# A change to a kernel

A Trainium2 kernel in raw Bass. Each change is traced through the code before it is run; then its result is given, and at the end why.

## The inputs

From the reference program:

~~~python
D_MODEL = 1024
BATCH = 1
SEQ = 256
DEPTH = 1
DEC_BATCH = 1
DEC_SEQ = 64
PAST_LEN = 512
CHUNK = 64
HEAD_DIM = 64
MIX_DIM = D_MODEL
ATT_DIM = MIX_DIM // 2
N_HEADS = ATT_DIM // HEAD_DIM
N_KV_HEADS = max(1, N_HEADS // 4)
Q_PER_KV = N_HEADS // N_KV_HEADS
KV_DIM = N_KV_HEADS * HEAD_DIM
CONV_DIM = MIX_DIM - ATT_DIM
CONV_W = 3
WINDOW = 128
WIN_CHUNKS = WINDOW // CHUNK
IN_DIM = ATT_DIM + 2 * KV_DIM + 3 * CONV_DIM
SPLITS = (ATT_DIM, ATT_DIM + KV_DIM, ATT_DIM + 2 * KV_DIM,
          ATT_DIM + 2 * KV_DIM + CONV_DIM, ATT_DIM + 2 * KV_DIM + 2 * CONV_DIM)
N_EXPERTS = 32
TOP_K = 4
D_FF = D_MODEL
SWIGLU_LIMIT = 7.0
SWIGLU_ALPHA = 1.702
ROW_BLOCK = 128
EPS = 1e-6
NEG = -1e30
kernel_name = 'hybrid_swa_sink_shortconv_moe_stream_step'
_drawn_inputs = setup_inputs
def setup_inputs(seed: int = 0) -> dict:
    key = jax.random.key(seed)
    ks = jax.random.split(key, 19)
    win_cache = min(WINDOW, PAST_LEN)
    def nrm(k, shape, scale=1.0):
        return jax.random.normal(k, shape, jnp.float32) * scale
    return {
        'x_prompt': nrm(ks[0], (BATCH, SEQ, D_MODEL)),
        'x_sample': nrm(ks[1], (DEC_BATCH, DEC_SEQ, D_MODEL)),
        'cache_k': nrm(ks[2], (DEPTH, DEC_BATCH, win_cache, N_KV_HEADS, HEAD_DIM)),
        'cache_v': nrm(ks[3], (DEPTH, DEC_BATCH, win_cache, N_KV_HEADS, HEAD_DIM)),
        'state_conv': nrm(ks[4], (DEPTH, DEC_BATCH, CONV_W - 1, CONV_DIM)),
        'norm1_g': 1.0 + nrm(ks[5], (DEPTH, D_MODEL), 0.1),
        'w_in': nrm(ks[6], (DEPTH, D_MODEL, IN_DIM), D_MODEL ** -0.5),
        'q_norm_g': 1.0 + nrm(ks[7], (DEPTH, HEAD_DIM), 0.1),
        'k_norm_g': 1.0 + nrm(ks[8], (DEPTH, HEAD_DIM), 0.1),
        'sinks': nrm(ks[9], (DEPTH, N_HEADS), 1.0),
        'conv_w': nrm(ks[10], (DEPTH, CONV_W, CONV_DIM), CONV_W ** -0.5),
        'w_out': nrm(ks[11], (DEPTH, MIX_DIM, D_MODEL), MIX_DIM ** -0.5),
        'norm2_g': 1.0 + nrm(ks[12], (DEPTH, D_MODEL), 0.1),
        'w_router': nrm(ks[13], (DEPTH, D_MODEL, N_EXPERTS), D_MODEL ** -0.5),
        'b_router': nrm(ks[14], (DEPTH, N_EXPERTS), 0.01),
        'w_gu': nrm(ks[15], (DEPTH, N_EXPERTS, D_MODEL, 2 * D_FF), D_MODEL ** -0.5),
        'b_gu': nrm(ks[16], (DEPTH, N_EXPERTS, 2 * D_FF), 0.01),
        'w_down': nrm(ks[17], (DEPTH, N_EXPERTS, D_FF, D_MODEL), D_FF ** -0.5),
        'b_down': nrm(ks[18], (DEPTH, N_EXPERTS, D_MODEL), 0.01),
    }
def setup_inputs(seed=0):
    import zlib
    import numpy as np
    out = dict(_drawn_inputs(seed))
    spreads = {}
    factors = {'q_norm_g': 2.719, 'sinks': 8.0, 'b_gu': 8.0, 'b_down': 8.0}
    for name, (base, spread) in spreads.items():
        noise = np.random.default_rng([zlib.crc32(name.encode()), seed]).standard_normal(out[name].shape)
        drawn = base * np.exp(spread * noise) if base else spread * noise
        out[name] = __import__('jax').numpy.asarray(drawn.astype(out[name].dtype))
    for name, factor in factors.items():
        out[name] = (out[name] * factor).astype(out[name].dtype)
    return out
~~~

## The kernel

This version passes the check below. Parts that the changes do not touch are left out, as marked.

~~~python
import itertools
from contextlib import ExitStack
import concourse.bass as bass
from concourse import mybir
ALU = mybir.AluOpType
ACT = mybir.ActivationFunctionType
AX = mybir.AxisListType
F32 = mybir.dt.float32
F32R = mybir.dt.float32r
I32 = mybir.dt.int32
P = 128
CHUNK = 64
HEAD_DIM = 64
# ... lines 14 to 17 left out
CAP = 64
NO_LOGIT = 3.0e38
def hybrid_layer_kernel(nc, x_prompt, x_sample, cache_k, cache_v, state_conv, norm1_g, w_in, q_norm_g,
# ... lines 21 to 23 left out
    SEQ, D = x_prompt.shape[1:]
    DEC = x_sample.shape[1]
# ... lines 26 to 29 left out
    ATT = NH * HEAD_DIM
    CONV = conv_w.shape[2]
    CW = conv_w.shape[1]
    WIN = cache_k.shape[2]
    NE = w_router.shape[2]
    FF = w_down.shape[2]
    KT = D // P
    FT = FF // P
    CT = CONV // P
    TOK = SEQ + DEC
    NT = 3
    TT = [(0, P), (P, P), (2 * P, DEC)]
# ... lines 42 to 45 left out
    MIX = (ATT + CONV) // P
    QKV = ATT + 2 * KV
    PAIRS = NE // 2
# ... lines 49 to 58 left out
    with ctx:
        def sb(name, shape, dt=F32):
            return ctx.enter_context(nc.sbuf_tensor(name, shape, dt))
        class Region:
# ... lines 63 to 67 left out
            def put(self, name, *shape, dt=F32, at=None, rows=P):
                size = 4
                for d in shape:
                    size *= d
                at = self.at if at is None else at
                assert at % 32 == 0 and at + size <= self.size, (self.name, name, at + size)
                self.at = at + -(-size // 32) * 32
                return nc.alloc_sbuf_tensor_at(name, [rows, *shape], dt, offset=self.base + at)
        def sem(name):
            return ctx.enter_context(nc.semaphore(name))
        ps = ctx.enter_context(nc.psum_tensor("ps", [P, 8, 512], F32))
        V_G1, V_CONV, V_QG, V_KG = 0, KT, KT + CW * CT, KT + CW * CT + 1
        V_STATE = V_KG + 1
        V_G2 = V_STATE + (CW - 1) * CT
# ... lines 82 to 96 left out
        work_region = Region("work_region", 39936)
        xT = [work_region.put(f"xT{b}", KT, 2 * CAP) for b in range(2)]
        gu_sb = work_region.put("gu_sb", FLAT)
        b_dn = work_region.put("b_dn", D, rows=NE)
        he = work_region.put("he", FT, 2 * CAP)
        y_hi = work_region.put("y_hi", D, dt=F32R)
        y_lo = work_region.put("y_lo", D, dt=F32R)
        oh = work_region.put("oh", NT, 2, CAP)
        ohg = work_region.put("ohg", NT, 2, CAP)
        ohT = work_region.put("ohT", NT * P, dt=F32R)
        gatesT = work_region.put("gatesT", NT * P, rows=NE)
        ge = work_region.put("ge", FT, 2 * CAP, at=8192)
        ue = work_region.put("ue", FT, 2 * CAP)
        he_last = work_region.put("he_last", FT, 2 * CAP, at=0)
        ohT_last = work_region.put("ohT_last", NT * P, dt=F32R, at=32768)
        v_nat = work_region.put("v_nat", NT, KV, at=0)
        k_out = work_region.put("k_out", 2, KV)
# ... lines 114 to 122 stand in the diff
        probsT = work_region.put("probsT", 2, 512, at=28672)
        qk_sq = work_region.put("qk_sq", 1 + QT, TOK, at=32768)
        junk = work_region.put("junk", D, at=28672)
        hT_short = work_region.put("hT_short", KT, DEC, at=16384)
        hT = work_region.put("hT", KT, P, at=8192)
        junk_h = work_region.put("junk_h", D)
        ident = sb("ident", [P, P])
# ... lines 130 to 135 stand in the diff
        u_last = sb("u_last", [P, 2, CT, CW - 1])
        sink_row = sb("sink_row", [P, NH])
        sink = sb("sink", [P, NH // 2])
        b_rt = sb("b_rt", [P, NE])
        b_guT = sb("b_guT", [P, 2 * FT, NE])
        x = sb("x", [P, NT, D])
        hn = sb("hn", [P, NT, D])
        ckT = sb("ckT", [P, P])
# ... lines 144 to 148 left out
        st = sb("st", [P, 4, NT])
# ... lines 150 to 162 left out
        x_in = [sem(f"x_in{t}") for t in range(2)]
        wqkv_in, wch_in, wb_in, wo_in = sem("wqkv_in"), sem("wch_in"), sem("wb_in"), sem("wo_in")
        first_marked = sem("first_marked")
        b_down_in, sink_in, router_in = sem("b_down_in"), sem("sink_in"), sem("router_in")
        vec_in, bias_in, ck_in, cv_in = (sem(n) for n in ("vec_in", "bias_in", "ck_in", "cv_in"))
        chunk_in = [sem(f"chunk_in{q}") for q in range(RING)]
        chunk_used = sem("chunk_used")
        kv_stored = sem("kv_stored")
        y_stored = sem("y_stored")
        zeroed, consts, eps_set, heads_set = sem("zeroed"), sem("consts"), sem("eps_set"), sem("heads_set")
        router_set, conv_pad = sem("router_set"), sem("conv_pad")
        x_sumsq, x_std, x_rstd, x_scaled = (sem(n) for n in ("x_sumsq", "x_std", "x_rstd", "x_scaled"))
        vec_turned, vec_ready = sem("vec_turned"), sem("vec_ready")
        bias_turned, bias_ready = sem("bias_turned"), sem("bias_ready")
        x_turned, xnT_ready = sem("x_turned"), sem("xnT_ready")
        qk_done, qk_squared, head_ss, head_std, head_rstd, qk_ready = (sem(n) for n in (
            "qk_done", "qk_squared", "head_ss", "head_std", "head_rstd", "qk_ready"))
        v_done, v_ready = sem("v_done"), sem("v_ready")
        u_kept, conv_stored, wo_used = sem("u_kept"), sem("conv_stored"), sem("wo_used")
        bch_done, c_copied, u_ready, cv_step, conv_mixed = (sem(n) for n in (
            "bch_done", "c_copied", "u_ready", "cv_step", "conv_mixed"))
        sink_set, scores_done, smx_step, smx_neg, exp_done, probs_ready = (sem(n) for n in (
            "sink_set", "scores_done", "smx_step", "smx_neg", "exp_done", "probs_ready"))
        probs_turned, probsT_ready, att_done, att_mixed = (sem(n) for n in (
            "probs_turned", "probsT_ready", "att_done", "att_mixed"))
        k_turned, k_out_ready, u_turned, u_out_ready = (sem(n) for n in (
            "k_turned", "k_out_ready", "u_turned", "u_out_ready"))
# ... lines 190 to 195 stand in the diff
        counts_ready = sem("counts_ready")
        rows_moved, round_set = sem("rows_moved"), sem("round_set")
        gates_turned, gatesT_ready = sem("gates_turned"), sem("gatesT_ready")
        oh_ready, ohg_step, ohg_ready, oh_turned, gate_ready, ohT_ready = (sem(n) for n in (
            "oh_ready", "ohg_step", "ohg_ready", "oh_turned", "gate_ready", "ohT_ready"))
        gathered, xT_front, xT_back = sem("gathered"), sem("xT_front"), sem("xT_back")
        hn_padded, x_padded = sem("hn_padded"), sem("x_padded")
        last_in, front_down, front_yh, front_yl, front_added = (sem(n) for n in (
            "last_in", "front_down", "front_yh", "front_yl", "front_added"))
        g_copied, u_copied, gu_turned = sem("g_copied"), sem("u_copied"), sem("gu_turned")
        g_biased, g_ready, u_biased, u_clipped, sig_ready, gs_ready, he_ready = (sem(n) for n in (
            "g_biased", "g_ready", "u_biased", "u_clipped", "sig_ready", "gs_ready", "he_ready"))
        yh_ready, yl_ready = sem("yh_ready"), sem("yl_ready")
        scattered, last_but_one, added, y_ready = (sem(n) for n in ("scattered", "last_but_one", "added", "y_ready"))
# ... lines 210 to 216 left out
        PT = ps[:, 0:2, :]
        AO = ps[:, 2, 0:256]
        KO = ps[:, 2, 256:512].rearrange("p (a n) -> p a n", a=2)
# ... lines 220 to 226 stand in the diff
        TURNED = ps[:, 0:2, :].rearrange("p a (k t) -> p (a k) t", t=P)
        TURNED_SHORT = ps[:, 0, :].rearrange("p (k t) -> p k t", t=DEC)
        TURNED_HALF = [ps[:, bank, :].rearrange("p (k t) -> p k t", t=P) for bank in (1, 0)]
        def gu_banks(j):
            return ps[:, 0:4, :] if j == 0 else ps[:, 4:8, :]
        def by_feature(banks):
            return banks.rearrange("p a n -> p (a n)").rearrange("p (a f c) -> p a f c", a=2, c=2 * CAP)
        def gathered_banks(j):
            first = 4 if j < 2 else 2
            return ps[:, first:first + 2, :].rearrange("p a n -> p (a n)").rearrange("p (k c) -> p k c", c=2 * CAP)
# ... lines 237 to 290 left out
        def _(sp):
# ... lines 292 to 321 left out
            for a, arrived in ((0, chunk_in), (1, None)):
                for n in (ALL - 2, ALL - 1):
                    e, c = ORDER[n]
                    part = slice(a * D, (a + 1) * D)
# ... lines 326 to 329 left out
            sp.dma_start(out_rows[:, :, HALF:D], x[:, 0:2, HALF:D]).then_inc(y_stored, 16)
            sp.wait_ge(added, ADDED_LATE + NT + 3)
            sp.dma_start(y_sample[0][:, HALF:D], x[0:DEC, 2, HALF:D]).then_inc(y_stored, 16)
# ... lines 333 to 344 left out
            sp.wait_ge(kv_stored, 6 * 16)
            sp.wait_ge(conv_stored, 2 * 16)
        @block.gpsimd
        def _(pool):
            pool.memset(ident[:, :], 0.0).then_inc(zeroed, 1)
# ... lines 350 to 355 left out
            pool.iota(row_ids[:, :], pattern=[[1, CAP]], base=1, channel_multiplier=0,
# ... lines 357 to 359 left out
            pool.memset(hn[DEC:P, NT - 1, :], 0.0).then_inc(hn_padded, 1)
# ... lines 361 to 364 left out
            pool.dma_start(rows_of(new_k_sample)[0:roll, :], ck_nat[DEC:WIN, :]).then_inc(kv_stored, 16)
            pool.wait_ge(cv_in, 16)
            pool.dma_start(rows_of(new_v_sample)[0:roll, :], cv_nat[DEC:WIN, :]).then_inc(kv_stored, 16)
# ... lines 368 to 374 stand in the diff
            pool.dma_start(rows_of(new_k_prompt), k_out[:, 0, :]).then_inc(kv_stored, 16)
            pool.dma_start(rows_of(new_k_sample)[roll:WIN, :], k_out[0:DEC, 1, :]).then_inc(kv_stored, 16)
            pool.wait_ge(counts_ready, 2)
            pool.dma_start(b_dn[:, :], b_down[0]).then_inc(b_down_in, 16)
            pool.wait_ge(u_out_ready, 2)
# ... lines 380 to 382 left out
        def _(pe):
            mm = nc.tensor.matmul
            pe.wait_ge(consts, 3)
            for t, (_, n) in enumerate(TT):
# ... lines 387 to 392 left out
                if t == 0:
                    pe.wait_ge(vec_in, 16 * 8)
                    nc.tensor.transpose(ps[:, B_VEC, 0:NV], vec_rows[:, :], ident[0:NV, 0:NV]).then_inc(vec_turned, 1)
                    pe.wait_ge(ck_in, 16)
                    nc.tensor.transpose(ps[:, B_VEC, P:2 * P], ck_nat[:, :], ident[:, :]).then_inc(vec_turned, 1)
# ... lines 398 to 403 left out
            pe.wait_ge(xnT_ready, len(TT) + 2)
# ... lines 405 to 490 left out
            def turn_keys():
                pe.wait_ge(v_ready, 2)
                nc.tensor.transpose(KO[:, 0, :], kT[:, SEQ - WIN:SEQ], ident[:, :])
                nc.tensor.transpose(KO[0:DEC, 1, :], kT[:, SEQ:TOK], ident[:, :]).then_inc(k_turned, 1)
            for n in range(3 * CT):
                j, part = n // 3, n % 3
# ... lines 497 to 524 left out
            def project_out(t, half, tiles=range(MIX)):
                t0, n = TT[t]
                for j in tiles:
                    last = mm(ps[0:n, OUT_BANK[t][half], :], mixT[:, j, t0:t0 + n],
                              w_o[:, j, half * HALF:(half + 1) * HALF], start=(j == 0), stop=(j == MIX - 1))
                    if j == MIX - 1:
                        last.then_inc(out_done, 1)
                    elif t == 1 and half == 1 and j % 2 == 1:
                        last.then_inc(wo_used, 1)
            def project_short():
                t0, n = TT[NT - 1]
                for j in range(MIX):
                    both = [mm(OUT_LAST[half], mixT[:, j, t0:t0 + n], w_o[:, j, half * HALF:(half + 1) * HALF],
                               start=(j == 0), stop=(j == MIX - 1)) for half in range(2)]
                for last in both:
                    last.then_inc(out_done, 1)
            def turn_h(t, out, tiles=range(KT)):
                _, n = TT[t]
# ... lines 543 to 554 stand in the diff
                mm(RK[:, 1, :], ones[:, :], sel[:, 0, :], start=False, stop=True, skip_group_check=True
                   ).then_inc(ranked, 1)
                for t in (0, 2):
                    mm(RK_LAST[:, 0, :], ones[:, :], sel[:, t, :], start=(t == 0), stop=False, skip_group_check=True)
            def ranks_last():
                pe.wait_ge(sel_ready, NT)
                mm(RK_LAST[:, 0, :], before[:, :], sel[:, 1, :], start=False, stop=True, skip_group_check=True
                   ).then_inc(ranked, 1)
                for t in range(NT):
# ... lines 564 to 572 stand in the diff
                                  start=(t == 0 and k % (KT // 2) == 0), stop=(t == tiles[-1]), skip_group_check=True)
                return last
            pe.wait_ge(att_mixed, NCH)
            pe.wait_ge(conv_mixed, CT)
            project_out(0, 0)
            project_out(0, 1)
            project_short()
            pe.wait_ge(h_ready, 2)
# ... lines 581 to 612 stand in the diff
                for s in range(2):
                    for j in range(CT):
                        last = nc.tensor.transpose(ps[0:CW - 1, 6 + s, j * P:(j + 1) * P], u_last[:, s, j, :],
                                                   ident[:, :])
                last.then_inc(u_turned, 1)
            def turn_gates():
                pe.wait_ge(rank_ready, 1)
                for t in range(NT):
                    last = nc.tensor.transpose(GT[:, t * P:(t + 1) * P], gates[:, t, :], ident[:, :])
# ... lines 622 to 648 left out
            def turn_gu(told, banks):
                for part, copied in enumerate((g_copied, u_copied)):
                    pe.wait_ge(copied, told)
# ... lines 652 to 655 left out
            def turn_oh(told):
                pe.wait_ge(ohg_ready, told)
# ... lines 658 to 661 left out
            def scatter(j, u):
                t, half = u // 2, u % 2
                cols = slice(half * HALF, (half + 1) * HALF)
                for y in (y_hi, y_lo):
                    last = mm(ps[:, half, :], ohT[:, t * P:(t + 1) * P], y[:, cols],
                              start=(y is y_hi), stop=(y is y_lo and j != BIASED), skip_group_check=True)
                if j == BIASED:
                    last = mm(ps[:, half, :], gatesT[:, t * P:(t + 1) * P], b_dn[:, cols], start=False, stop=True,
                              skip_group_check=True)
                last.then_inc(scattered, 1)
            def keep_left():
                pe.wait_ge(added, 2 * NT * (PAIRS - 2))
                pe.wait_ge(u_biased, PAIRS)
                pe.wait_ge(x_padded, 1)
                for t in range(NT):
                    mm(ps[:, LAST_BANK[2 * t], :], ident[:, :], x[:, t, 0:HALF], start=True, stop=False,
# ... lines 678 to 683 stand in the diff
                    if k == (KT // 2 if j == 0 else 0):
                        pe.wait_ge(xT_back, j + 1)
                    gate_up(j, k)
                    if k == 3 and j == 0:
# ... lines 688 to 693 stand in the diff
                    if k in (1, 3, 5) and j >= 2:
                        if k == 1:
                            pe.wait_ge(ohT_ready, j - 1)
# ... lines 697 to 704 left out
                    if k in (3, 5) and j + 1 < PAIRS:
# ... lines 706 to 709 left out
                        gather(j + 1, (k - 3) // 2).then_inc(gathered, 1)
                if j == 0:
                    continue
                pe.wait_ge(he_ready, j)
                if j + 1 < PAIRS:
                    pe.wait_ge(xT_front, j + 2)
                    pe.wait_ge(xT_back, j + 2)
# ... lines 717 to 754 left out
            pe.wait_ge(he_ready, PAIRS)
# ... lines 756 to 775 left out
            def again(n, e):
                pe.wait_ge(added, n * 2 * NT + ADDED_LATE)
                pe.wait_ge(oh_ready, n + PAIRS)
                for half in range(2):
                    gather(PAIRS, half, experts=1).then_inc(gathered, 1)
                turn_oh(n + PAIRS)
                pe.wait_ge(xT_front, n + PAIRS)
                pe.wait_ge(xT_back, n + PAIRS)
# ... lines 784 to 791 left out
                pe.wait_ge(he_ready, n + PAIRS)
# ... lines 793 to 813 left out
        def _(act):
            A = nc.scalar.activation
            rows = vec_rows
            act.dma_start(rows[V_G1:V_G1 + KT, :], norm1_g.rearrange("l (k p) -> (l k) p", p=P)).then_inc(vec_in, 16)
# ... lines 818 to 825 left out
            act.dma_start(rows[V_G2:NV, :], norm2_g.rearrange("l (k p) -> (l k) p", p=P)).then_inc(vec_in, 16)
            act.dma_start(ck_nat[:, :], cache_k[0, 0].rearrange("t h d -> t (h d)")).then_inc(ck_in, 16)
            act.dma_start(cv_nat[:, :], cache_v[0, 0].rearrange("t h d -> t (h d)")).then_inc(cv_in, 16)
            act.dma_start(sink_row[:, :], sinks.to_broadcast([P, NH])).then_inc(sink_in, 16)
            act.wait_ge(eps_set, 1)
            for t, (_, n) in enumerate(TT):
# ... lines 832 to 834 left out
                A(junk[0:n, :], x[0:n, t, :], ACT.Square, accum_out=st[0:n, 0, t:t + 1]).then_inc(x_sumsq, 1)
# ... lines 836 to 838 left out
            def square_head(i):
                act.wait_ge(qk_done, i + 1)
                A(qk_sq[:, i, :], ps[:, QK_BANK[i], 0:TOK], ACT.Square).then_inc(qk_squared, 1)
# ... lines 842 to 845 left out
            for i in range(1 + QT):
                square_head(i)
                if i == 0:
                    act.wait_ge(bias_turned, 1)
                    nc.scalar.copy(b_guT[:, :, :].rearrange("p f e -> p (f e)"), ps[:, 6, :]).then_inc(bias_ready, 1)
# ... lines 851 to 853 left out
            nc.scalar.copy(v_nat[:, 0:2, :].rearrange("p t n -> p (t n)"), ps[:, V_BANK, 0:2 * P]).then_inc(v_ready, 1)
            nc.scalar.copy(v_nat[0:DEC, 2, :], ps[0:DEC, V_BANK, 2 * P:3 * P]).then_inc(v_ready, 1)
            root_head(QT)
            def exps(c):
                off, n = key_window(c)
                act.wait_ge(smx_neg, 2 * (c + 1))
                for b in range(4):
                    A(probs[:, b, off:off + n], SC[:, b, off:off + n], ACT.Exp, bias=smx[:, 2, b:b + 1],
                      scale=HEAD_DIM ** -0.5, accum_out=smx[:, 4, b:b + 1]).then_inc(exp_done, 1)
                A(smx[:, 5, :], smx[:, 3, :], ACT.Exp).then_inc(exp_done, 1)
# ... lines 864 to 873 left out
            for n in range(3 * CT):
                if n % 3 == 0:
# ... lines 876 to 878 left out
                    nc.scalar.copy(c_sb[:, :], ps[:, BCH_BANK[0], 0:TOK]).then_inc(c_copied, 1)
# ... lines 880 to 884 left out
                elif n == 1:
                    act.wait_ge(k_turned, 1)
                    nc.scalar.copy(k_out[:, 0, :], KO[:, 0, :]).then_inc(k_out_ready, 1)
                    nc.scalar.copy(k_out[0:DEC, 1, :], KO[0:DEC, 1, :]).then_inc(k_out_ready, 1)
            act.wait_ge(u_ready, CT)
            for s, at in enumerate((SEQ, UW - (CW - 1))):
                nc.scalar.copy(u_last[:, s, :, :], uT[:, :, at:at + CW - 1]).then_inc(u_kept, 1)
            def square_h(t):
                _, n = TT[t]
                nth = NTH_TILE.index(t)
                act.wait_ge(h_ready, 2 * (nth + 1))
                if nth:
                    act.wait_ge(h_sumsq, nth)
                A(junk_h[0:n, :], x[0:n, t, :], ACT.Square, accum_out=st[0:n, 0, t:t + 1]).then_inc(h_sumsq, 1)
            def root_h(t):
                _, n = TT[t]
# ... lines 901 to 927 stand in the diff
                act.wait_ge(g_ready, told)
                A(xT[j % 2][:, :, :], ge[:, :, :], ACT.Sigmoid, scale=ALPHA).then_inc(sig_ready, 1)
            def scale_y(told, rows):
# ... lines 931 to 938 stand in the diff
                    act.wait_ge(gates_turned, 1)
                    nc.scalar.copy(gatesT[:, :], GT).then_inc(gatesT_ready, 1)
                    act.wait_ge(u_turned, 1)
                    for s in range(2):
                        nc.scalar.copy(u_out[:, s, :], ps[0:CW - 1, 6 + s, :]).then_inc(u_out_ready, 1)
                if j >= 1:
                    sigmoid(j, j - 1)
                if j >= 2:
# ... lines 947 to 956 stand in the diff
                copy_g(gu_banks(j))
            sigmoid(PAIRS, PAIRS - 1)
            act.wait_ge(chunk_used, used_up_to(NE - 3, CH - 1))
# ... lines 960 to 964 left out
            A(y_hi[:, 0:HALF], Y_LAST[:, 0, :], ACT.Copy, scale=gate_row[:, 0:1]).then_inc(front_yh, 1)
            act.wait_ge(chunk_used, ALL)
            A(y_hi[:, HALF:D], Y_LAST[:, 1, :], ACT.Copy, scale=gate_row[:, 0:1]).then_inc(yh_ready, 1)
            for t, (_, n) in enumerate(TT):
                act.wait_ge(scattered, 2 * NT * (PAIRS - 2) + t + 1)
                nc.scalar.copy(x[0:n, t, 0:HALF], ps[0:n, LAST_BANK[2 * t], :]).then_inc(front_added, 1)
            act.wait_ge(front_added, 2)
            act.dma_start(y_prompt[0].rearrange("(t p) d -> p t d", p=P)[:, :, 0:HALF], x[:, 0:2, 0:HALF]
                          ).then_inc(y_stored, 16)
            act.wait_ge(front_added, 3)
# ... lines 975 to 981 stand in the diff
                act.wait_ge(chunk_used, n * CH + ALL)
                scale_y(n + PAIRS, Y)
            further_rounds(act, again)
        @block.vector
        def _(dve):
# ... lines 987 to 989 left out
            V.memset(head_ones[:, :], 0.0).then_inc(heads_set, 1)
            dve.wait_ge(heads_set, 1)
# ... lines 992 to 997 stand in the diff
            V.memset(uT[:, :, 0:CW - 1], 0.0).then_inc(conv_pad, 1)
            for t, (_, n) in enumerate(TT):
                dve.wait_ge(x_std, t + 1)
                V.reciprocal(st[0:n, 2, t:t + 1], st[0:n, 1, t:t + 1]).then_inc(x_rstd, 1)
                dve.wait_ge(x_rstd, t + 1)
                V.tensor_scalar(hn[0:n, t, :], x[0:n, t, :], st[0:n, 2, t:t + 1], None, ALU.mult
                                ).then_inc(x_scaled, 1)
            dve.wait_ge(vec_turned, 2)
            V.tensor_copy(vec[:, :], ps[:, B_VEC, 0:NV]).then_inc(vec_ready, 1)
            V.tensor_copy(ckT[:, :], ps[:, B_VEC, P:2 * P]).then_inc(vec_ready, 1)
            dve.wait_ge(vec_ready, 1)
            for t, (t0, n) in enumerate(TT):
# ... lines 1010 to 1016 left out
            V.tensor_copy(uT[:, :, SEQ + CW - 1:SEQ + 2 * (CW - 1)],
                          vec[:, V_STATE:V_G2].rearrange("p (r c) -> p c r", r=CW - 1)).then_inc(conv_pad, 1)
            for i in range(1 + QT):
# ... lines 1020 to 1022 left out
                if i == 0:
                    V.scalar_tensor_tensor(out=kT[:, :], in0=ps[:, QK_BANK[i], 0:TOK], scalar=vec[:, V_KG:V_KG + 1],
                                           in1=qk_sq[:, i, :], op0=ALU.mult, op1=ALU.mult).then_inc(qk_ready, 1)
# ... lines 1026 to 1040 left out
            def softmax(c):
# ... lines 1042 to 1048 left out
                V.scalar_tensor_tensor(out=smx[:, 1, :], in0=smx[:, 0, :], scalar=HEAD_DIM ** -0.5, in1=sink[:, :],
                                       op0=ALU.mult, op1=ALU.max).then_inc(smx_step, 1)
                dve.wait_ge(smx_step, S + 2)
                V.tensor_scalar(smx[:, 2, :], smx[:, 1, :], -1.0, None, ALU.mult).then_inc(smx_neg, 1)
# ... lines 1053 to 1058 left out
                V.tensor_tensor(probs[:, :, off:off + n], probs[:, :, off:off + n],
                                smx[:, 7, :].unsqueeze(2).to_broadcast([P, 4, n]), ALU.mult).then_inc(probs_ready, 1)
            def convolve(j):
# ... lines 1062 to 1076 left out
                V.tensor_scalar(cv[:, :], uT[:, j, 0:W], tap(0), None, ALU.mult).then_inc(cv_step, 1)
                dve.wait_ge(cv_step, 3 * j + 2)
                V.scalar_tensor_tensor(out=cv[:, :], in0=uT[:, j, 1:1 + W], scalar=tap(1), in1=cv[:, :],
                                       op0=ALU.mult, op1=ALU.add).then_inc(cv_step, 1)
                dve.wait_ge(cv_step, 3 * j + 3)
                V.scalar_tensor_tensor(out=cv[:, :], in0=uT[:, j, 2:2 + W], scalar=tap(2), in1=cv[:, :],
                                       op0=ALU.mult, op1=ALU.add).then_inc(rows_moved, 1)
# ... lines 1084 to 1102 left out
            def add_h(t, half):
                _, n = TT[t]
                cols = slice(half * HALF, (half + 1) * HALF)
                dve.wait_ge(out_done, (1, 5, 4)[t] + (half if t < 2 else 0))
                out = ps[0:n, OUT_BANK[t][half], :] if t < 2 else OUT_LAST[half]
                V.tensor_tensor(x[0:n, t, cols], out, x[0:n, t, cols], ALU.add).then_inc(h_ready, 1)
            def invert_h(t):
# ... lines 1110 to 1120 stand in the diff
                ins.then_inc(route, 1)
                dve.wait_ge(route, n_route[0])
            def choose(t):
                _, n = TT[t]
                nth = NTH_TILE.index(t)
                dve.wait_ge(logits_done, nth + 1)
                dve.wait_ge(h_rstd, nth + 1)
                then(V.scalar_tensor_tensor(out=lg[0:n, t, :], in0=LG[t][0:n, :], scalar=st[0:n, 2, t:t + 1],
                                            in1=b_rt[0:n, :], op0=ALU.mult, op1=ALU.add))
# ... lines 1130 to 1133 left out
                V.tensor_scalar(neg_top[0:n, t:t + 1], top8[0:n, t, 0:1], -1.0, None, ALU.mult).then_inc(top_ready, 1)
                dve.wait_ge(sel_ready, nth + 1)
            def rank_tiles(tiles, src, told):
                dve.wait_ge(ranked, told)
                then(V.scalar_tensor_tensor(out=rank[:, tiles, :], in0=src, scalar=1.0, in1=sel[:, tiles, :],
                                            op0=ALU.add, op1=ALU.mult))
                n = len(range(NT)[tiles])
                return V.tensor_tensor(oh[:, tiles, :, :],
# ... lines 1142 to 1148 stand in the diff
            add_h(0, 1)
# ... lines 1150 to 1167 stand in the diff
                then(V.tensor_reduce(gsum[:, :], gates[:, :, :], AX.X, ALU.add))
                then(V.memset(gsum[DEC:P, 2:3], 1.0))
                then(V.reciprocal(gsum[:, :], gsum[:, :]))
                then(V.tensor_tensor(gates[:, :, :], gates[:, :, :],
                                     gsum[:, :].unsqueeze(2).to_broadcast([P, NT, NE]), ALU.mult))
# ... lines 1173 to 1178 left out
            def mark(e, experts=2):
                return V.tensor_tensor(
                    oh[:, :, 0:experts, :],
                    row_ids[:, :].unsqueeze(1).unsqueeze(1).to_broadcast([P, NT, experts, CAP]),
                    rank[:, :, bass.ds(e, experts)].unsqueeze(3).to_broadcast([P, NT, experts, CAP]), ALU.is_equal)
            def mark_gates(told, e, experts=2):
                V.tensor_tensor(
                    ohg[:, :, 0:experts, :],
                    row_ids[:, :].unsqueeze(1).unsqueeze(1).to_broadcast([P, NT, experts, CAP]),
                    rank[:, :, bass.ds(e, experts)].unsqueeze(3).to_broadcast([P, NT, experts, CAP]), ALU.is_equal
                    ).then_inc(ohg_step, 1)
                dve.wait_ge(ohg_step, told)
                V.tensor_tensor(ohg[:, :, 0:experts, :], ohg[:, :, 0:experts, :],
                                gates[:, :, bass.ds(e, experts)].unsqueeze(3).to_broadcast([P, NT, experts, CAP]),
                                ALU.mult).then_inc(ohg_ready, 1)
            def split_ohT(told, to):
# ... lines 1195 to 1203 stand in the diff
                each = 2 * CAP // experts
                def biased(part, to):
                    to_e = to[:, :, :].rearrange("p f (s c) -> p f s c", c=each)
                    bias = b_guT[:, part * FT:(part + 1) * FT, bass.ds(e, experts)].unsqueeze(3)
                    return V.tensor_tensor(to_e,
                                           by_feature(banks)[:, part, :, :].rearrange("p f (s c) -> p f s c", c=each),
                                           bias.to_broadcast([P, FT, experts, each]), ALU.add)
                dve.wait_ge(gu_turned, 2 * told - 1)
                biased(0, ge).then_inc(g_biased, 1)
                dve.wait_ge(g_biased, told)
                V.tensor_scalar(ge[:, :, :], ge[:, :, :], LIMIT, None, ALU.min).then_inc(g_ready, 1)
                dve.wait_ge(gu_turned, 2 * told)
                biased(1, ue).then_inc(u_biased, 1)
                dve.wait_ge(u_biased, told)
                V.tensor_scalar(ue[:, :, :], ue[:, :, :], LIMIT, -LIMIT, ALU.min, ALU.max).then_inc(u_clipped, 1)
            def hidden(told, j, to=he):
                sg = xT[j % 2]
                dve.wait_ge(sig_ready, told)
                V.tensor_tensor(sg[:, :, :], ge[:, :, :], sg[:, :, :], ALU.mult).then_inc(gs_ready, 1)
                dve.wait_ge(u_clipped, told)
                dve.wait_ge(gs_ready, told)
                V.scalar_tensor_tensor(out=to[:, :, :], in0=ue[:, :, :], scalar=1.0, in1=sg[:, :, :],
                                       op0=ALU.add, op1=ALU.mult).then_inc(he_ready, 1)
            def split_yl(told, rows):
                dve.wait_ge(yh_ready, told)
                V.scalar_tensor_tensor(out=y_lo[:, :], in0=rows.rearrange("p a n -> p (a n)"),
                                       scalar=gate_row[:, 0:1], in1=y_hi[:, :],
                                       op0=ALU.mult, op1=ALU.subtract).then_inc(yl_ready, 1)
            def add_rows(base, u, bank):
                t, half = u // 2, u % 2
                _, m = TT[t]
                cols = slice(half * HALF, (half + 1) * HALF)
# ... lines 1236 to 1242 stand in the diff
                    mark(2 * j + 2).then_inc(oh_ready, 1)
                if j == 0:
                    finish_routing()
# ... lines 1246 to 1251 left out
                        dve.wait_ge(chunk_used, used_up_to(2 * j - 3, CH - 1))
                    hidden(j, j - 1)
                if j >= 2:
# ... lines 1255 to 1266 stand in the diff
                    mark_gates(j, 2 * j - 2)
                dve.wait_ge(chunk_used, used_up_to(2 * j + 1, GUC - 1))
                if j >= 1:
                    dve.wait_ge(he_ready, j)
# ... lines 1271 to 1288 left out
            for half in range(2):
                dve.wait_ge((front_yh, yh_ready)[half], (1, PAIRS)[half])
                cols = slice(half * HALF, (half + 1) * HALF)
                V.scalar_tensor_tensor(out=y_lo[:, cols], in0=Y_LAST[:, half, :], scalar=gate_row[:, 0:1],
                                       in1=y_hi[:, cols], op0=ALU.mult, op1=ALU.subtract
                                       ).then_inc((front_yl, yl_ready)[half], 1)
            for t, (_, n) in enumerate(TT):
                dve.wait_ge(scattered, 2 * NT * (PAIRS - 2) + NT + t + 1)
                V.tensor_tensor(x[0:n, t, HALF:D], ps[0:n, LAST_BANK[2 * t + 1], :], x[0:n, t, HALF:D], ALU.add
                                ).then_inc(added, 1)
            def next_round(q):
                V.tensor_scalar(row_ids[:, :], row_ids[:, :], float(CAP), None, ALU.add).then_inc(round_set, 1)
                dve.wait_ge(round_set, q)
                V.memset(smx[:, 0, 2:3], 0.0)
            def again(n, e):
                dve.wait_ge(added, n * 2 * NT + ADDED_LATE)
# ... lines 1305 to 1311 stand in the diff
                gate_and_up(n + PAIRS, gu_banks(PAIRS), e, 1)
                hidden(n + PAIRS, PAIRS)
                dve.wait_ge(gate_ready, n + PAIRS)
# ... lines 1315 to 1319 left out
_INS = ['x_prompt', 'x_sample', 'cache_k', 'cache_v', 'state_conv', 'norm1_g', 'w_in', 'q_norm_g', 'k_norm_g',
        'sinks', 'conv_w', 'w_out', 'norm2_g', 'w_router', 'b_router', 'w_gu', 'b_gu', 'w_down', 'b_down']
# ... lines 1322 to 1340 left out
~~~

## The check

Each version is built for the chip and then run in the instruction-level simulator with its race detector on. The run must end, and the outputs must be finite and agree with the reference within bounds. A version can fail by a data race, a semaphore race, a deadlock, NaN or inf, wrong values, a read of memory that it has not written, or a refusal by the build. The simulator fills memory that was never written with NaN and refuses most reads of bytes that still belong to an earlier tile. The race detector takes semaphore waits and drains, with what follows from them, as order. Queue order serves between TensorE's matmuls and transposes, except in the row-tile case below; on another engine it does not order a compute instruction's write after an earlier compute instruction's read, whatever the distance. It also counts as data races, when nothing orders them, two engines on one PSUM bank and 32-partition quadrant, reads included; two matmuls from different row tiles of one tiling mode into one bank and quadrant; and two Pool instructions in which different Q7 cores both read or both write the same 16 partitions, the cores being counted from each operand's start partition. A wait on an engine's compute instruction covers its earlier compute instructions. Most reads of SBUF or PSUM bytes last written under another tensor's name are refused, padding included.

## Change 1, to the kernel above

~~~diff
--- before.py
+++ after.py
@@ -114,9 +114,9 @@
         ck_nat = work_region.put("ck_nat", KV)
         cv_nat = work_region.put("cv_nat", KV)
         vec_rows = work_region.put("vec_rows", P, rows=NV)
-        g2 = work_region.put("g2", D, at=4096)
         xnT = work_region.put("xnT", KT, TOK, at=8192)
         w_rt = work_region.put("w_rt", KT, NE)
+        lg_parts = work_region.put("lg_parts", P)
         qT = work_region.put("qT", NCH, NH // NKV, CHUNK, at=20480)
         kT = work_region.put("kT", TOK)
         c_sb = work_region.put("c_sb", TOK)
@@ -130,6 +130,7 @@
         ones = sb("ones", [P, P])
         before = sb("before", [P, P])
         head_ones = sb("head_ones", [P, P])
+        fold = sb("fold", [P, NE])
         row_ids = sb("row_ids", [P, CAP])
         eps = sb("eps", [P, 1])
         vec = sb("vec", [P, NV])
@@ -190,6 +191,7 @@
         out_done, h_ready, h_sumsq, h_std, h_rstd, hn_ready = (sem(n) for n in (
             "out_done", "h_ready", "h_sumsq", "h_std", "h_rstd", "hn_ready"))
         h_turned, hT_ready, logits_done = sem("h_turned"), sem("hT_ready"), sem("logits_done")
+        fold_set, parts_done, parts_copied = sem("fold_set"), sem("parts_done"), sem("parts_copied")
         router_scaled, counted = sem("router_scaled"), sem("counted")
         route, top_ready, gexp_done, sel_ready, ranked, rank_ready = (sem(n) for n in (
             "route", "top_ready", "gexp_done", "sel_ready", "ranked", "rank_ready"))
@@ -220,7 +222,8 @@
         OUT_BANK = [(3, 4), (5, 6)]
         OUT_LAST = [ps[0:DEC, 7, :], ps[DEC:2 * DEC, 2, :]]
         NTH_TILE = (0, 2, 1)
-        LG = [ps[:, bank, 0:NE] for bank in (3, 5, 4)]
+        LG_PARTS = [ps[:, bank, 0:P] for bank in (3, 6, 4)]
+        LG = [ps[:, bank, P:P + NE] for bank in (3, 6, 4)]
         RK = ps[:, 7, 0:2 * NE].rearrange("p (t e) -> p t e", t=2)
         RK_LAST = ps[:, 2, 0:NE].unsqueeze(1)
         COUNTS = ps[:, 7, 2 * NE:3 * NE]
@@ -368,7 +371,6 @@
             pool.wait_ge(v_ready, 2)
             pool.dma_start(w_rt[:, :, :], w_router.rearrange("l (k p) e -> p (l k) e", p=P)).then_inc(router_in, 16)
             pool.dma_start(b_rt[:, :], b_router.to_broadcast([P, NE])).then_inc(router_in, 16)
-            pool.dma_start(g2[:, :], norm2_g.to_broadcast([P, D])).then_inc(router_in, 16)
             pool.dma_start(rows_of(new_v_prompt), v_nat[:, 1, :]).then_inc(kv_stored, 16)
             pool.dma_start(rows_of(new_v_sample)[roll:WIN, :], v_nat[0:DEC, 2, :]).then_inc(kv_stored, 16)
             pool.wait_ge(k_out_ready, 2)
@@ -543,12 +545,18 @@
                 for i, k in enumerate(tiles):
                     last = nc.tensor.transpose(out[:, i, :], x[0:n, t, k * P:(k + 1) * P], ident[0:n, 0:n])
                 last.then_inc(h_turned, 1)
+            def logit_parts(t):
+                _, n = TT[t]
+                for k in range(KT):
+                    q = k % 4
+                    last = mm(LG_PARTS[t][q * NE:(q + 1) * NE, 0:n], w_rt[:, k, :],
+                              (hT_short if t == NT - 1 else hT)[:, k, 0:n], start=(k < 4), stop=(k >= 4))
+                    if k >= 4:
+                        last.then_inc(parts_done, 1)
             def logits(t):
                 _, n = TT[t]
-                for k in range(KT):
-                    last = mm(LG[t][0:n, :], (hT_short if t == NT - 1 else hT)[:, k, 0:n], w_rt[:, k, :],
-                              start=(k == 0), stop=(k == KT - 1))
-                last.then_inc(logits_done, 1)
+                pe.wait_ge(parts_copied, NTH_TILE.index(t) + 1)
+                mm(LG[t][0:n, :], lg_parts[:, 0:n], fold[:, :], start=True, stop=True).then_inc(logits_done, 1)
             def ranks_first():
                 pe.wait_ge(sel_ready, 2)
                 mm(RK[:, :, :], before[:, :], sel[:, 0:NT:2, :], start=True, stop=False, skip_group_check=True)
@@ -564,9 +572,9 @@
                     last = mm(COUNTS, ones[:, :], sel[:, t, :], start=(t == 0), stop=(t == NT - 1),
                               skip_group_check=True)
                 last.then_inc(counted, 1)
-            def gather(j, half, tiles=range(NT), experts=2):
+            def gather(j, half, tiles=range(NT), experts=2, some=slice(None)):
                 out = gathered_banks(j)
-                for k in range(half * KT // 2, (half + 1) * KT // 2):
+                for k in range(half * KT // 2, (half + 1) * KT // 2)[some]:
                     for t in tiles:
                         last = mm(out[:, k, 0:experts * CAP], hn[:, t, k * P:(k + 1) * P],
                                   oh[:, t, 0:experts, :].rearrange("p s c -> p (s c)"),
@@ -581,32 +589,40 @@
             turn_h(0, TURNED)
             project_out(1, 0, range(MIX // 2))
             pe.wait_ge(router_scaled, 1)
+            pe.wait_ge(fold_set, 4)
             pe.wait_ge(hT_ready, 1)
+            logit_parts(0)
+            project_out(1, 0, range(MIX // 2, MIX - 2))
             logits(0)
-            project_out(1, 0, range(MIX // 2, MIX))
+            project_out(1, 0, range(MIX - 2, MIX))
             pe.wait_ge(h_ready, 4)
             turn_h(2, TURNED_SHORT)
-            project_out(1, 1, range(MIX // 2))
+            project_out(1, 1, range(2))
             pe.wait_ge(hT_ready, 2)
+            logit_parts(2)
+            project_out(1, 1, range(2, MIX // 2))
             logits(2)
             pe.wait_ge(h_ready, 5)
             turn_h(1, TURNED_HALF[0], range(KT // 2))
-            project_out(1, 1, range(MIX // 2, MIX))
+            project_out(1, 1, range(MIX // 2, MIX - 1))
             ranks_first()
-            pe.wait_ge(h_ready, 6)
-            turn_h(1, TURNED_HALF[1], range(KT // 2, KT))
-            pe.wait_ge(hT_ready, 4)
-            logits(1)
+            project_out(1, 1, range(MIX - 1, MIX))
             pe.wait_ge(first_marked, 1)
             pe.wait_ge(hn_padded, 1)
             pe.wait_ge(hn_ready, 2)
-            gather(0, 0, (0, 2))
+            gather(0, 0, (0, 2), some=slice(0, 2))
+            pe.wait_ge(h_ready, 6)
+            turn_h(1, TURNED_HALF[1], range(KT // 2, KT))
+            gather(0, 0, (0, 2), some=slice(2, 4))
+            pe.wait_ge(hT_ready, 4)
+            logit_parts(1)
+            gather(0, 1, (0, 2), some=slice(0, 2))
+            logits(1)
+            gather(0, 1, (0, 2), some=slice(2, 4))
             ranks_last()
-            gather(0, 1, (0, 2))
             pe.wait_ge(oh_ready, 1)
             pe.wait_ge(hn_ready, NT)
-            for half in range(2):
-                gather(0, half, (1,)).then_inc(gathered, 1)
+            gather(0, 0, (1,)).then_inc(gathered, 1)
             def turn_u():
                 pe.wait_ge(u_kept, 2)
                 pe.wait_ge(gatesT_ready, 1)
@@ -678,6 +694,8 @@
                        skip_group_check=True)
             for j in range(PAIRS):
                 pe.wait_ge(xT_front, j + 1)
+                if j == 1:
+                    pe.wait_ge(u_out_ready, 2)
                 if j >= 2:
                     pe.wait_ge(u_biased, j)
                 for k in range(GUC):
@@ -688,6 +706,7 @@
                         turn_u()
                     if k == 1:
                         if j == 0:
+                            gather(0, 1, (1,)).then_inc(gathered, 1)
                             turn_gates()
                         if j == 1:
                             turn_gu(1, gu_banks(0))
@@ -901,27 +920,39 @@
                 act.wait_ge(h_sumsq, NTH_TILE.index(t) + 1)
                 A(st[0:n, 1, t:t + 1], st[0:n, 0, t:t + 1], ACT.Sqrt, bias=eps[0:n, :], scale=1.0 / D
                   ).then_inc(h_std, 1)
+            def scale_h(t):
+                _, n = TT[t]
+                act.wait_ge(h_rstd, NTH_TILE.index(t) + 1)
+                A(hn[0:n, t, :], x[0:n, t, :], ACT.Copy, scale=st[0:n, 2, t:t + 1]).then_inc(hn_ready, 1)
+            def copy_parts(t):
+                _, n = TT[t]
+                nth = NTH_TILE.index(t)
+                act.wait_ge(parts_done, 4 * (nth + 1))
+                if nth:
+                    act.wait_ge(logits_done, nth)
+                nc.scalar.copy(lg_parts[:, 0:n], LG_PARTS[t][:, 0:n]).then_inc(parts_copied, 1)
             square_h(0)
             act.wait_ge(h_turned, 1)
             nc.scalar.copy(hT[:, :, :], TURNED).then_inc(hT_ready, 1)
             root_h(0)
+            scale_h(0)
+            copy_parts(0)
             square_h(2)
             root_h(2)
             act.wait_ge(h_turned, 2)
             nc.scalar.copy(hT_short[:, :, :], TURNED_SHORT).then_inc(hT_ready, 1)
-            act.wait_ge(logits_done, 1)
-            for half in range(2):
-                act.wait_ge(h_turned, 3 + half)
-                nc.scalar.copy(hT[:, half * KT // 2:(half + 1) * KT // 2, :], TURNED_HALF[half]).then_inc(hT_ready, 1)
+            scale_h(2)
+            copy_parts(2)
+            act.wait_ge(h_turned, 3)
+            nc.scalar.copy(hT[:, 0:KT // 2, :], TURNED_HALF[0]).then_inc(hT_ready, 1)
             square_h(1)
+            copy_parts(1)
             root_h(1)
+            scale_h(1)
             def exp_gates():
                 act.wait_ge(top_ready, NT)
                 for t, (_, n) in enumerate(TT):
                     A(gates[0:n, t, :], lg[0:n, t, :], ACT.Exp, bias=neg_top[0:n, t:t + 1]).then_inc(gexp_done, 1)
-            def copy_xT(told, j):
-                act.wait_ge(gathered, 2 * told - 1)
-                nc.scalar.copy(xT[j % 2][:, 0:KT // 2, :], gathered_banks(j)[:, 0:KT // 2, :]).then_inc(xT_front, 1)
             def copy_g(banks):
                 nc.scalar.copy(gu_sb[:, 0:FF], banks[:, 0:2, :].rearrange("p a n -> p (a n)")).then_inc(g_copied, 1)
             def sigmoid(told, j):
@@ -931,8 +962,6 @@
                 act.wait_ge(gate_ready, told)
                 A(y_hi[:, :], rows.rearrange("p a n -> p (a n)"), ACT.Copy, scale=gate_row[:, 0:1]
                   ).then_inc(yh_ready, 1)
-            act.wait_ge(kv_stored, 6 * 16)
-            copy_xT(1, 0)
             exp_gates()
             for j in range(PAIRS):
                 if j == 0:
@@ -947,10 +976,6 @@
                     act.wait_ge(chunk_used, used_up_to(2 * j - 3, CH - 1))
                     act.wait_ge(scattered, 2 * NT * (j - 2))
                     scale_y(j - 1, Y)
-                if j + 1 < PAIRS:
-                    if j >= 1:
-                        act.wait_ge(he_ready, j)
-                    copy_xT(j + 2, j + 1)
                 act.wait_ge(chunk_used, used_up_to(2 * j + 1, GUC - 1))
                 if j >= 1:
                     act.wait_ge(he_ready, j)
@@ -975,7 +1000,6 @@
             act.dma_start(y_sample[0][:, 0:HALF], x[0:DEC, 2, 0:HALF]).then_inc(y_stored, 16)
             def again(n, e):
                 act.wait_ge(scattered, n * 2 * NT + 2 * NT * (PAIRS - 2))
-                copy_xT(n + PAIRS, PAIRS)
                 act.wait_ge(chunk_used, n * CH + ALL - DNC)
                 copy_g(gu_banks(PAIRS))
                 sigmoid(n + PAIRS, PAIRS)
@@ -992,6 +1016,9 @@
             for g in range(2):
                 half = slice(g * HEAD_DIM, (g + 1) * HEAD_DIM)
                 V.memset(head_ones[half, half], 1.0).then_inc(heads_set, 1)
+            for q in range(P // NE):
+                part = slice(q * NE, (q + 1) * NE)
+                V.tensor_copy(fold[part, :], ident[part, part]).then_inc(fold_set, 1)
             V.memset(gates[DEC:P, NT - 1, :], 0.0).then_inc(router_set, 1)
             V.memset(sel[DEC:P, NT - 1, :], 0.0).then_inc(router_set, 1)
             V.memset(top4[:, :, :], NO_LOGIT).then_inc(router_set, 1)
@@ -1110,11 +1137,6 @@
                 _, n = TT[t]
                 dve.wait_ge(h_std, NTH_TILE.index(t) + 1)
                 V.reciprocal(st[0:n, 2, t:t + 1], st[0:n, 1, t:t + 1]).then_inc(h_rstd, 1)
-            def norm_h(t):
-                _, n = TT[t]
-                dve.wait_ge(h_rstd, NTH_TILE.index(t) + 1)
-                V.scalar_tensor_tensor(out=hn[0:n, t, :], in0=x[0:n, t, :], scalar=st[0:n, 2, t:t + 1],
-                                       in1=g2[0:n, :], op0=ALU.mult, op1=ALU.mult).then_inc(hn_ready, 1)
             n_route = [0]
             def then(ins):
                 n_route[0] += 1
@@ -1142,7 +1164,7 @@
                                        row_ids[:, :].unsqueeze(1).unsqueeze(1).to_broadcast([P, n, 2, CAP]),
                                        rank[:, tiles, 0:2].unsqueeze(3).to_broadcast([P, n, 2, CAP]), ALU.is_equal)
             dve.wait_ge(router_set, 3)
-            dve.wait_ge(router_in, 48)
+            dve.wait_ge(router_in, 32)
             V.tensor_tensor(w_rt[:, :, :], w_rt[:, :, :],
                             vec[:, V_G2:NV].unsqueeze(2).to_broadcast([P, KT, NE]), ALU.mult).then_inc(router_scaled, 1)
             add_h(0, 0)
@@ -1150,18 +1172,17 @@
             add_h(2, 0)
             add_h(2, 1)
             invert_h(0)
-            norm_h(0)
             choose(0)
             add_h(1, 0)
             invert_h(2)
-            norm_h(2)
             choose(2)
+            rank_tiles(slice(0, NT, 2), RK[:, :, :], 1).then_inc(first_marked, 1)
             add_h(1, 1)
-            rank_tiles(slice(0, NT, 2), RK[:, :, :], 1).then_inc(first_marked, 1)
+            dve.wait_ge(h_turned, 4)
+            V.tensor_copy(hT[:, KT // 2:KT, :], TURNED_HALF[1]).then_inc(hT_ready, 1)
             invert_h(1)
             choose(1)
             rank_tiles(slice(1, 2), RK_LAST[:, :, :], 2).then_inc(oh_ready, 1)
-            norm_h(1)
             def finish_routing():
                 dve.wait_ge(gexp_done, NT)
                 then(V.tensor_tensor(gates[:, :, :], gates[:, :, :], sel[:, :, :], ALU.mult))
@@ -1195,9 +1216,13 @@
                 dve.wait_ge(oh_turned, told)
                 V.tensor_reduce(gate_row[:, :], OT[:, 0:NT * P], AX.X, ALU.add).then_inc(gate_ready, 1)
                 V.tensor_scalar(to[:, :], OT[:, 0:NT * P], 0.0, None, ALU.is_gt).then_inc(ohT_ready, 1)
-            def copy_xT(told, j):
-                dve.wait_ge(gathered, 2 * told)
-                V.tensor_copy(xT[j % 2][:, KT // 2:KT, :], gathered_banks(j)[:, KT // 2:KT, :]).then_inc(xT_back, 1)
+            def copy_xT(told, j, half):
+                tiles = slice(half * KT // 2, (half + 1) * KT // 2)
+                gain = vec[:, V_G2 + half * KT // 2:V_G2 + (half + 1) * KT // 2].unsqueeze(2)
+                dve.wait_ge(gathered, 2 * told - 1 + half)
+                V.tensor_tensor(xT[j % 2][:, tiles, :], gathered_banks(j)[:, tiles, :],
+                                gain.to_broadcast([P, KT // 2, 2 * CAP]), ALU.mult
+                                ).then_inc((xT_front, xT_back)[half], 1)
             def copy_u(banks):
                 V.tensor_copy(gu_sb[:, FF:FLAT], banks[:, 2:4, :].rearrange("p a n -> p (a n)")).then_inc(u_copied, 1)
             def gate_and_up(told, banks, e, experts=2):
@@ -1236,7 +1261,8 @@
                 dve.wait_ge(scattered, base + u + 1)
                 V.tensor_tensor(x[0:m, t, cols], ps[0:m, bank, :], x[0:m, t, cols], ALU.add).then_inc(added, 1)
             dve.wait_ge(kv_stored, 6 * 16)
-            copy_xT(1, 0)
+            copy_xT(1, 0, 0)
+            copy_xT(1, 0, 1)
             for j in range(PAIRS):
                 if j + 1 < PAIRS:
                     dve.wait_ge(gathered, 2 * (j + 1))
@@ -1255,12 +1281,13 @@
                     dve.wait_ge(gate_ready, j - 1)
                     dve.wait_ge(scattered, 2 * NT * (j - 2))
                     split_yl(j - 1, Y)
-                    for u in range(2 * NT):
+                for u in range(2 * NT):
+                    if j >= 2:
                         add_rows(2 * NT * (j - 2), u, u % 2)
-                if j + 1 < PAIRS:
-                    if j >= 1:
-                        dve.wait_ge(he_ready, j)
-                    copy_xT(j + 2, j + 1)
+                    if u in (3, 5) and j + 1 < PAIRS:
+                        if j >= 1:
+                            dve.wait_ge(he_ready, j)
+                        copy_xT(j + 2, j + 1, (u - 3) // 2)
                 if j >= 1:
                     if j >= 2:
                         dve.wait_ge(oh_turned, j - 1)
@@ -1305,7 +1332,8 @@
                 dve.wait_ge(oh_turned, n + PAIRS - 1)
                 mark(e, 1).then_inc(oh_ready, 1)
                 mark_gates(n + PAIRS, e, 1)
-                copy_xT(n + PAIRS, PAIRS)
+                for half in range(2):
+                    copy_xT(n + PAIRS, PAIRS, half)
                 split_ohT(n + PAIRS, ohT)
                 dve.wait_ge(chunk_used, n * CH + ALL - DNC)
                 copy_u(gu_banks(PAIRS))
~~~

### Trace

1. The hunks in order.
   - `g2` goes; `lg_parts` (512 bytes) follows `w_rt`.
   - `fold` [P, 32] and the semaphores `fold_set`, `parts_done`, `parts_copied` are new.
   - `LG` moves to banks 3, 6, 4 (for t = 0, 1, 2), columns 128:160; `LG_PARTS` takes columns 0:128 of the same banks.
   - The Pool queue drops one router DMA, so the wait falls from 48 to 32.
   - TensorE gets `logit_parts`, a folding `logits`, `gather(some=)`, a new router order and a `u_out_ready` wait at j=1. The second half of the last gather piece moves into pair 0.
   - ScalarE gets `scale_h` and `copy_parts`; it loses `copy_xT` and the second half of the last `hT` copy.
   - VectorE builds `fold`, copies that `hT` half, drops `norm_h`, and does both `copy_xT` halves times the gain, interleaved with `add_rows`.

2. Space and aliases. `xnT` runs 8192 to 18432, `w_rt` to 19456, `lg_parts` to 19968; `qT` starts at 20480. `hT_short` ends at 18432. `b_dn` covers 16384 to 20480 on 32 rows and overlays `lg_parts`. Its DMA follows `counts_ready` 2, whose increments are not printed. `counted` is raised in `ranks_last()`, after `logits(1)` in TensorE order, so a count made from it covers the last read. No byte clash shows.

3. Arithmetic of the split. k=0..3 start and k=4..7 stop, with q=k%4 writing partitions 32q to 32q+31. Each start clears its own quadrant of the bank, as the Trainium skill's PSUM page states for `first_mm`. These are column tiles with K=128, so no two row tiles meet in a bank. `fold[32q+i, i]` is 1, so `lg_parts.T @ fold` sums the four parts to [n, 32]. `logits` starts a new group in the bank only after `parts_copied`, when ScalarE has read the parts.

4. Counts. `parts_done` rises 4 per tile in order 0, 2, 1, giving 4, 8, 12, which match `4 * (nth + 1)`. Reuse of `lg_parts` waits `logits_done` nth. `hT_ready` reaches 1 and 2 on ScalarE, then one from each engine. Only 4 is awaited after that, and VectorE's increment follows `h_turned` 4, which follows TensorE's wait for 2. No wait can be met by the wrong increment.

5. Does `hT` get overwritten early now that ScalarE's separate `act.wait_ge(logits_done, 1)` line is gone? `copy_parts(0)` waits `parts_done` 4, after all `logit_parts(0)` reads, and precedes the half copy. VectorE's half waits `h_turned` 4, also after those reads. `TURNED_HALF[1]` is bank 0, whose short transpose was read before `hT_ready` 2. Closed.

6. Banks. Bank 3 is written for tile 0 after `h_ready` 2. Bank 4 for tile 2 was read by `add_h(0, 1)`, also under `h_ready` 2. Bank 6 for tile 1 held `project_out(1, 1)`, read before `h_ready` 6. `gather(0, 0)` writes bank 4 after `first_marked`, which VectorE raises after `choose(2)` has read it. `gather(0, 1)` writes bank 5, read by `add_h(1, 0)` earlier still. Moving tile 1's logits to bank 6 is what lets that gather run around them.

7. Split gather. k=0 and k=4 with t=0 carry start; the slices 0:2 and 2:4 add no other start in banks 4 and 5. The tile-1 pieces have start false and accumulate. The inserted work is in banks 0, 6, 2 and 7. Sums are kept.

8. Is there a cycle in the router? TensorE `ranks_first` needs `sel_ready` 2, hence `logits_done` 2, hence ScalarE `copy_parts(2)`, after `scale_h(2)`. That needs `h_rstd` 2, after `add_h(1, 0)`, which needs `out_done` 5, already issued. VectorE `add_h(1, 1)` needs `out_done` 6, issued after `ranks_first` without waiting for VectorE. Then `h_ready` 6 gives `h_turned` 4, `hT_ready` 4, `parts_done` 12, `parts_copied` 3 and `logits_done` 3. `root_h(1)` follows `copy_parts(1)`, and its result is not needed by `logit_parts(1)`. No cycle.

9. Start of the pairs. `gather(0, 0, (1,))` gives `gathered` 1 and `xT_front` 1. TensorE runs k=0 and k=1, then the second half gives `gathered` 2 and `xT_back` 1, awaited at k=4. `turn_gates` needs `rank_ready` from VectorE, which by then needs only `gathered` 2. At k=3 `gather(1, 0)` writes bank 4, read before `xT_front` 1; bank 5 is rewritten at k=5, after `xT_back` 1.

10. Middle pair, j=5: the base is 18. VectorE adds u=0..3, then waits `gathered` 13; TensorE issues that gather at k=3. VectorE then adds u=4 and 5 and waits `gathered` 14, from k=5. The scatter waits at lines 697 to 704 are left out. Adds 0..3 precede the first copy, and the printed placement at 3 and 5 matches the gathers. At j=0 and 1 only the copies run. At j=15 there is no copy. `again` awaits both halves by the same formula.

11. Which orders went with ScalarE's `copy_xT`? TensorE's `xT_front` wait once implied that `u_out` had been read from banks 6 and 7 before pair 1 used banks 4 to 7; `u_out_ready` 2 now replaces it. ScalarE's `kv_stored` wait protected bytes 0 to 4096. VectorE keeps it before both copies, and `sigmoid` writes `xT` only after they were consumed. Overwriting the sigmoid buffer still waits `he_ready` j.

12. Values. `hn` is now x times rstd; the gain is `vec[:, V_G2 + k]` on partition p, feature k·128+p, which is the partition layout of the gathered rows. `w_rt` already carries the gain for the router. Pad rows of `hn` are zeroed under `hn_padded`. ScalarE's write of `hn` waits `h_rstd`, covering VectorE's earlier writes, and `h_turned` covers the old transposes. `router_in` 32 matches two DMAs.

13. `V.tensor_copy(fold[part, :], ident[part, part])` is VectorE's new early read of Pool's `ident`. The only wait printed ahead of it is `heads_set`, which is VectorE's own. Could it meet Pool still writing `ident`? Pool's completing lines 350 to 355 and VectorE's opening lines 987 to 989 are left out, so neither a wait on `consts` nor its absence can be shown. The point stays open. TensorE's `fold_set` 4 wait does cover the later use of `fold`.

14. Weighing. Router counts, banks, the accumulation flags and the replaced ScalarE orders all close. The riskiest new access inside the pair loop is the reuse of banks 6 and 7 in pair 1, closed by `pe.wait_ge(u_out_ready, 2)`. The one open place is the `ident` read; a data race there would be the failure if the opening lines hold no wait. No printed line establishes a fault, so the forecast is a pass with real doubt on that read.

Verdict before the run: it passes the check (chance of passing: 60 in 100).

### Result

The version passed the check. It also gave the right result on a Trainium2 chip.

## Why change 1 passed

A near version failed with a data race:

~~~text
PsumBankConflict: PSUM bank conflict (core 0): PE WRITE(ps) and the earlier Activation READ(ps) both use PSUM bank 6, partitions 0-31, and nothing orders them: the earlier instruction is Activation instruction #91 and engine PE is only synchronized with Activation instructions through #90.
Prior Instruction I-4939 : ACT TensorCopy wait:S[u_turned]>=1 out=[dt.float32@probsT_83_set:[[1024, 2], [1, 512]]] in=[dt.float32@ps_set+3072:[[4096, 2], [1, 512]]]  update:S[u_out_ready]++1
[cut]
~~~

From that version to this one:

~~~diff
--- before.py
+++ after.py
@@ -695,4 +695,6 @@
             for j in range(PAIRS):
                 pe.wait_ge(xT_front, j + 1)
+                if j == 1:
+                    pe.wait_ge(u_out_ready, 2)
                 if j >= 2:
                     pe.wait_ge(u_biased, j)
~~~

The change takes `copy_xT` off ScalarE. Before it, ScalarE raised `xT_front` for pair 1 after its two `u_out` copies. So TensorE's `pe.wait_ge(xT_front, j + 1)` at j=1 also meant that banks 6 and 7 had been read. VectorE now raises `xT_front`, and that carries nothing about those copies. Pair 1 uses `gu_banks(1)`, which is `ps[:, 4:8, :]`.

`if j == 1: pe.wait_ge(u_out_ready, 2)` restores the order. Both copies increment `u_out_ready`, so 2 covers bank 6 and bank 7.

The near version lacks only those two lines. Its message names the ScalarE copy from `ps_set+3072`, and 3072 / 512 = 6, so it is the s=0 `u_out` copy, instruction #91. TensorE knew ScalarE only through #90, likely the `gatesT` copy that `turn_u` waits for. The TensorE write is not identified in the message; it is likely pair 1's first `gate_up` into bank 6.

The deciding rule is in the message and the check, and the Trainium skill's PSUM page agrees: two engines on one bank and quadrant must be ordered, reads included. The version with the wait passed in the simulator and gave the right result on a chip. The near version on a chip: not run.

The trace in hindsight. The forecast was right. Step 11 decided it: it found that `xT_front` had stopped implying the `u_out` reads of banks 6 and 7, and named `u_out_ready` 2 as the replacement. Step 14 ranked the same access as the riskiest, which the near version's message confirms.

No step reaches a false conclusion, but two are worded too narrowly. Step 7's bank list leaves out pair 0's `gate_up` at k=0 and 1, which now runs before `gather(0, 1, (1,))` and goes to `gu_banks(0)`, banks 0 to 3, clear of bank 5. Step 9's "needs only `gathered` 2" holds for TensorE's part alone: VectorE also waits `kv_stored` 96 and `gexp_done` 3 on that path. Recounted: `copy_parts` waits 4, 8, 12; `h_ready` 6; base 18 and `gathered` 13 and 14 at j=5; `lg_parts` ends at 19968.

Step 13 left open whether VectorE's read of `ident` for `fold` is ordered after Pool's writes, since those lines are left out. The pass settles that for the race detector. Steps 2 and 10 also rested partly on left-out lines, for `counts_ready` and the scatter waits; no failure arose there.

To carry over. When a copy that raises a semaphore moves to another engine, list the earlier PSUM reads on the old engine that the wait on that semaphore also covered. Check that each bank's next TensorE write has another wait on those reads.
